# A change to a kernel

A Trainium2 kernel in raw Bass. Each change is traced through the code before it is run; then its result is given, and at the end why.

## The inputs

From the reference program:

~~~python
D_MODEL = 1024
BATCH = 1
SEQ = 512
DEPTH = 1
DEC_BATCH = 1
DEC_SEQ = 32
PAST_LEN = 256
CHUNK = 64
D_CONV = D_MODEL // 2
CONV_A_W = 3
D_SSD = D_MODEL // 2
SSD_HEAD_DIM = 64
SSD_HEADS = D_SSD // SSD_HEAD_DIM
SSD_GROUPS = 2
SSD_HPG = SSD_HEADS // SSD_GROUPS
SSD_STATE = 128
SSD_CONV_W = 4
XBC_DIM = D_SSD + 2 * SSD_GROUPS * SSD_STATE
IN_SIZES = (D_CONV, D_CONV, D_CONV, D_SSD, XBC_DIM, SSD_HEADS)
IN_DIM = sum(IN_SIZES)
D_MIX = D_CONV + D_SSD
N_MEM = 256
MEM_HEADS = 4
MEM_HEAD_DIM = D_MODEL // MEM_HEADS
D_ATT = MEM_HEADS * MEM_HEAD_DIM
PEER_HEADS = 8
N_KEYS = 128
N_EXPERTS = N_KEYS * N_KEYS
PEER_TOPK = 16
PEER_DK = 256
PEER_DK_HALF = PEER_DK // 2
PEER_BLOCK = 128
EPS = 1e-6
kernel_name = "hybrid_stream_conv_ssd_peer_step"
~~~

The reference program's inputs, by name, type and shape:

~~~text
x_prompt: float32 [1, 512, 1024]
x_sample: float32 [1, 32, 1024]
mem_prompt: float32 [1, 256, 1024]
cache_conv_a: float32 [1, 1, 2, 512]
cache_conv_ssd: float32 [1, 1, 3, 1024]
state_ssd: float32 [1, 1, 8, 64, 128]
cache_mem_k: float32 [1, 1, 256, 4, 256]
cache_mem_v: float32 [1, 1, 256, 4, 256]
ln_mix_w: float32 [1, 1024]
w_in: float32 [1, 1024, 3080]
conv_a_w: float32 [1, 3, 512]
conv_s_w: float32 [1, 4, 1024]
conv_s_b: float32 [1, 1024]
dt_bias: float32 [1, 8]
a_log: float32 [1, 8]
d_skip: float32 [1, 8]
ssd_norm_w: float32 [1, 512]
w_out: float32 [1, 1024, 1024]
ln_mem_w: float32 [1, 1024]
mem_norm_w: float32 [1, 1024]
w_mq: float32 [1, 1024, 1024]
w_mk: float32 [1, 1024, 1024]
w_mv: float32 [1, 1024, 1024]
w_mo: float32 [1, 1024, 1024]
ln_ffn_w: float32 [1, 1024]
w_pq: float32 [1, 1024, 2048]
sub_keys: float32 [1, 8, 2, 128, 128]
u_tab: float32 [1, 16384, 1024]
v_tab: float32 [1, 16384, 1024]
final_norm_w: float32 [1024]
~~~

## The kernel

This version passes the check below. Parts that the changes do not touch are left out, as marked.

~~~python
from contextlib import ExitStack
import numpy as np
import concourse.bass as bass
from concourse import mybir
ALU = mybir.AluOpType
ACT = mybir.ActivationFunctionType
AXX = mybir.AxisListType.X
F32 = mybir.dt.float32
U32 = mybir.dt.uint32
P = 128
D = 1024
DC = D // P
SEQ, SAM = 512, 32
NT = 5
NP = SEQ // P
DCONV, DSSD, XBC = 512, 512, 1024
HS, HP, NS = 8, 64, 128
NMEM, MH, MD = 256, 4, 256
PH, NK, TOPK = 8, 128, 16
EPS = 1e-6
NEG = -3.0e38
NB = 6
BW = 256
NW = 3
RA, RB = 4, 8
RD = 4
VE = 1
STEPS = NP * PH + 2
SM_MIX, SM_MEMN, SM_LMEM, SM_SSD, SM_CA, SM_CS, SM_CB, SM_HA, SM_HS = 0, 8, 16, 24, 28, 40, 72, 80, 88
SM_ROWS = 112
TG = [[0, 1], [2, 3, 4]]
NG = [2 * P, 2 * P + SAM]
QP4 = TOPK // 4
A_STEPS = 2 * PH
SHARED = A_STEPS - 1
def rows(t):
    return P if t < NP else SAM
def group(t):
    return int(t >= 2)
def dense(g):
    s = []
    if g == 0:
        s += [("const",)]
    s += [("norm", 0, t) for t in TG[g]]
    if g == 0:
        s += [("memn", 0), ("memn", 1)]
    s += [("in", g, b, m) for b in ("gc", "v", "gb", "x0") for m in range(4)]
    s += [("keep", g, "u"), ("keep", g, "x0")]
    s += [("ca", g, 0), ("ca", g, 1), ("in", g, "x1", 0), ("ca", g, 2), ("in", g, "x1", 1), ("ca", g, 3), ("cs", g, 0),
          ("in", g, "x1", 2), ("cs", g, 1), ("in", g, "x1", 3), ("dt", g), ("keep", g, "x1"), ("cs", g, 2)]
    z = [("z", g, q, t) for q in range(2) for t in TG[g]]
    for c in range(3, 8):
        s += z[:1] + [("cs", g, c)]
        z = z[1:]
    s += z
    kv = [("kv", kv, q, mt) for kv in range(2) for q in range(4) for mt in range(2)] if g == 0 else [("oc",)]
    for t in TG[g]:
        for part in ("s1", "s2", "s3", "s4"):
            s += [(part, t)] + kv[:2]
            kv = kv[2:]
        if t >= NP - 1:
            s += [("ho", t - NP + 1)]
    s += kv
    if g == 0:
        s += [("kt", 0, 0, q) for q in range(4)]
    s += [("o", g, q, t) for q in range(4) for t in TG[g]]
    s += [("norm", 1, t) for t in TG[g]]
    if g == 1:
        s += [("kt", 1, st, q) for st in range(2) for q in range(4)]
    s += [("q", g, m) for m in range(8)]
    for i, t in enumerate(TG[g]):
        s += [("a1", t)] + ([("a2", TG[g][i - 1])] if i else [])
    s += [("a2", TG[g][-1])]
    s += [("mo", g, q, t) for q in range(4) for t in TG[g]]
    s += [("norm", 2, t) for t in TG[g]]
    s += [("sk", g, q) for q in range(4)]
    s += [("pq", g, m) for m in range(16)]
    s += [("sc", t, b) for t in TG[g] for b in range(4)]
    return s
COST = {"norm": 1.6, "in": 3.8, "q": 3.8, "pq": 3.8, "z": 3.4, "o": 3.4, "mo": 3.4, "s1": 2, "s2": 2, "s3": 3, "s4": 1,
        "a1": 3.4, "a2": 3.8, "sc": 0.9, "kt": 0.4, "sk": 0.4, "ca": 1.5, "cs": 1.5}
def mix():
    gather = [x for i in range(A_STEPS) for x in [("g", i, k) for k in range(4)] + [("r", i)]]
    gather.insert(gather.index(("g", PH, 3)) + 1, ("leave", 0))
    gather.insert(gather.index(("r", PH + 1)) + 1, ("final", 0))
    slots = [x for x in gather if x[0] == "g" and x[1] < A_STEPS - 2]
    work, out, spent, k = dense(1), [], 0.0, 0
    total = sum(COST.get(w[0], 0.5) for w in work)
    for x in gather:
        out.append(x)
        if x in slots:
            k += 1
            while work and spent < total * k / len(slots):
                spent += COST.get(work[0][0], 0.5)
                out.append(work.pop(0))
    return out + work
DENSE0, MIX = dense(0), mix()
def jobs_of(seg):
    k = seg[0]
    if k == "const":
        return [("sm", "D"), ("hi", "D")]
    if k == "norm":
        return [(("xt", seg[1], seg[2], q), "A" if seg[1] == 2 else "D") for q in range(2)]
    if k == "memn":
        return [(("mt", seg[1], q), "D") for q in range(2)]
    if k == "in":
        _, g, b, m = seg
        return [(seg, "D" if b == "v" or (g == 0 and b[0] == "x" and m % 2) else "A")]
    if k in ("z", "kv", "q", "sk", "pq", "ho"):
        return [(seg, "A")]
    if k == "kt":
        return [(seg, "A" if seg[1] else "D")]
    if k == "sc":
        return [(seg, "A" if seg[2] % 2 or seg[1] >= 2 else "D")]
    if k in ("dt", "o", "mo", "oc"):
        return [(seg, "D")]
    if k == "s1":
        return [(("tx", seg[1]), "A"), (("tb", seg[1]), "A"), (("ac", seg[1]), "D"), (("cb", seg[1]), "D")]
    if k == "s2":
        return [(("ab", seg[1], 0), "A"), (("ab", seg[1], 1), "A")]
    if k == "s3":
        return [(("yo", seg[1]), "D"), (("yd", seg[1]), "D"), (("st", seg[1]), "D")]
    if k == "s4":
        return [(("yt", seg[1]), "D")]
    if k == "a1":
        return [(("s", seg[1], hp), "A") for hp in range(2)]
    if k == "a2":
        return [(("pt", seg[1], q), "A") for q in range(2)] + [(("ot", seg[1], q), "A") for q in range(2)]
    return []
JOBS = [j for seg in DENSE0 + MIX for j in jobs_of(seg)]
SEQN = {k: n for n, (k, _) in enumerate(JOBS)}
OWNER = dict(JOBS)
ORD = {}
for _own in "AD":
    for _i, _k in enumerate(k for k, o in JOBS if o == _own):
        ORD[_k] = _i
ROOTS = [s for s in DENSE0 + MIX if s[0] in ("norm", "memn", "s4", "leave")] + [("leave", t) for t in range(1, NT)]
SCALED = [s for s in ROOTS if s[0] != "leave"]
BLOCKS = []
for _g in range(2):
    _l = TG[_g][-1]
    BLOCKS += [("w_in", c + BW * h, ("in", _g, b, 2 * h + 1))
               for b, c in (("gc", 512), ("v", 1024), ("gb", 0), ("x0", 2048), ("x1", 2560)) for h in range(2)]
    BLOCKS += [("w_in", 1536 + BW * q, ("z", _g, q, _l)) for q in range(2)]
    if _g == 0:
        BLOCKS += [(w, BW * q, ("kv", kv, q, 1)) for kv, w in enumerate(("w_mk", "w_mv")) for q in range(4)]
    BLOCKS += [("w_out", BW * q, ("o", _g, q, _l)) for q in range(4)]
    BLOCKS += [("w_mq", BW * q, ("q", _g, 2 * q + 1)) for q in range(4)]
    BLOCKS += [("w_mo", BW * q, ("mo", _g, q, _l)) for q in range(4)]
    BLOCKS += [("w_pq", BW * q, ("pq", _g, 2 * q + 1)) for q in range(8)]
def pe_row(i, s):
    if isinstance(i, int) and i < SHARED:
        return i * (TOPK - QP4 * VE) + s // RA * (RA - VE) + s % RA
    return i * TOPK + (s - SHARED * QP4 * VE)
def dve_row(i, s):
    return i * QP4 * VE + s // RA * VE + s % RA - (RA - VE)
def on_dve(i, s):
    return isinstance(i, int) and i < SHARED and s % RA >= RA - VE
BLOCK_AT = {b: i for i, b in enumerate((w, c, k[1] if k[0] != "kv" else 0) for w, c, k in BLOCKS)}
TOPK_LINKS = 24
def build_program(nc, a, o):
    ctx = ExitStack()
    with ctx:
        def sb(name, shape, dt=F32):
            return ctx.enter_context(nc.sbuf_tensor(name, shape, dt))
        def sem(name):
            return ctx.enter_context(nc.semaphore(name))
        X = sb("X", [P, NT, D])
        XN = sb("XN", [P, NT, D])
        ident = sb("ident", [P, P])
        tri = sb("tri", [P, P])
        stk = sb("stk", [P, P])
        EPSC = sb("EPSC", [P, 1])
        iota_i = sb("iota_i", [P, TOPK], mybir.dt.int32)
        iota = sb("iota", [P, TOPK])
        SMR = sb("SMR", [SM_ROWS, P])
        SMT = sb("SMT", [P, SM_ROWS])
        G_FFN = sb("G_FFN", [P, D])
        G_FIN = sb("G_FIN", [P, D])
        VB = sb("VB", [P, 3 * HS])
        IDX = sb("IDX", [P, NT * P], U32)
        OC = sb("OC", [P, 64])
        OCT = sb("OCT", [64, P])
        HU = sb("HU", [P, 4, 2])
        HX = sb("HX", [P, 8, 3])
        DTV = sb("DTV", [P, 8, 3 * HS])
        WDT = sb("WDT", [P, DC, HS])
        E3 = sb("E3", [P, 3 * HS])
        EX = sb("EX", [P, 3 * HS])
        EA = sb("EA", [P, HS])
        SS = sb("SS", [P, 32])
        RS = sb("RS", [P, 32])
        MX = sb("MX", [P, 2 * MH])
        PSM = sb("PSM", [P, 4 * MH])
        HST = sb("HST", [P, 2, 512])
        BIG = sb("BIG", [P, 3 * DC * BW + 4096 + 2 * RA * D])
        PT_ = sb("PEER", [P, 2700])
        AR = sb("AR", [P, 15816])
        PSB = ctx.enter_context(nc.psum_tensor("PSB", [P, 8, 512], F32))
        def cut(mem, off, *shape):
            n = int(np.prod(shape))
            v = mem[:, off:off + n]
            if len(shape) == 2:
                v = v.rearrange("p (a b) -> p a b", a=shape[0])
            if len(shape) == 3:
                v = v.rearrange("p (a b c) -> p a b c", a=shape[0], b=shape[1])
            return v
        WB = cut(BIG, 0, NW, DC, BW)
        SCA = cut(BIG, 6144, 2, 2 * PH * NK)
        ring_a = cut(BIG, 10240, 2 * RA, D)
        UA, VA = ring_a[:, 0:RA], ring_a[:, RA:2 * RA]
        UB, VB_ = cut(BIG, 0, RB, D), ring_a
        LU, LG, LX = [2 + 256, 2 + 256 + 2 + SAM], [256, 256 + 2 + SAM], [3 + 256, 3 + 256 + 3 + SAM]
        XTg = [cut(AR, 0, DC, n) for n in NG]
        U = cut(AR, 2304, 4, LU[1])
        GB = cut(AR, 3472, 4, LG[1])
        XB = cut(AR, 4632, 8, LX[1])
        YBT = cut(AR, 6984, 4, NG[1])
        ZS = cut(AR, 8136, 3, 512)
        XTK = cut(AR, 9672, HS, HP)
        CT = cut(AR, 9672, 2, LX[1])
        XDT = cut(AR, 10184, HS, HP)
        XDD = cut(AR, 10696, HS, HP)
        BT = cut(AR, 11208, 256)
        CBM = cut(AR, 11464, 2, P)
        Y = cut(AR, 11720, HS, HP)
        T1 = cut(AR, 12232, HS, HP)
        DA = cut(AR, 12744, HS, P)
        LE = cut(AR, 13768, HS, P)
        HO = cut(AR, 14792, 2, 512)
        V0 = cut(BIG, 10240, 2, D)
        MEM = V0
        K0 = cut(BIG, 12288, 2, D)
        S0 = cut(BIG, 12288, 4, P)
        MT = cut(BIG, 14336, DC, NMEM)
        KT0 = cut(BIG, 6144, DC, NMEM)
        PR = cut(AR, 0, MH, NMEM)
        PT = cut(AR, 1024, 8, P)
        QTg = [cut(AR, 2304, DC, n) for n in NG]
        KB = [cut(AR, 2304, 2, D), cut(AR, 4608, 2, D)]
        VV = cut(AR, 6656, 2, 2, D)
        KTB = cut(AR, 10752, 2, DC, NMEM)
        QPg = [cut(AR, 2304, 16, n) for n in NG]
        SKT = cut(AR, 6912, 16, P)
        SK = cut(AR, 8960, 16, P)
        SCB = cut(AR, 8960, 3, 2 * PH * NK)
        g_ = [0]
        def take_(*shape, u=False):
            n = int(np.prod(shape))
            v = PT_[:, g_[0]:g_[0] + n]
            g_[0] += n
            if u:
                v = v.bitcast(U32)
            if len(shape) == 2:
                v = v.rearrange("p (a b) -> p a b", a=shape[0])
            return v
        DG = take_(RD, P)
        TS, TS2 = take_(2, P), take_(2, P)
        TV, TI = take_(2, TOPK), take_(2, TOPK, u=True)
        COF = take_(256)
        CO = COF.rearrange("p (a b) -> p a b", a=TOPK)
        CO2 = take_(256)
        CV, CP = take_(TOPK), take_(TOPK, u=True)
        CA = take_(2, TOPK, u=True)
        EQ, EQS = take_(2, TOPK * TOPK), take_(2, TOPK)
        LGS = take_(PH, TOPK)
        LGF = LGS.rearrange("p h k -> p (h k)")
        GS = take_(2, PH)
        GE, GSUM, GR = take_(2, TOPK), take_(2), take_(2)
        HID, GH, WT = take_(2, TOPK), take_(2, TOPK), take_(2, TOPK)
        IU, IV = take_(2, TOPK, u=True), take_(2, TOPK, u=True)
        assert g_[0] <= 2700, g_[0]
        x_in = [sem(f"x_in{t}") for t in range(NT)]
        small_in, vec_in, mem_in, state_in, wdt_in = map(sem, "small_in vec_in mem_in state_in wdt_in".split())
        kv_in, sk_in, gain_in = map(sem, "kv_in sk_in gain_in".split())
        w_in = [sem(f"w_in{i}") for i in range(NW)]
        const_step, const_ok = sem("const_step"), sem("const_ok")
        pe_done = sem("pe_done")
        ev = {"A": sem("act_drained"), "D": sem("dve_drained")}
        act_step, dve_step = sem("act_step"), sem("dve_step")
        root_done = sem("root_done")
        xs_done = sem("xs_done")
        conv_done, silu_done, kept = sem("conv_done"), sem("silu_done"), sem("kept")
        oc_done, outs = sem("oc_done"), sem("outs")
        sp_nx, sp_e, sp_u, sp_l, ea_done, dta_done = map(sem, "sp_nx sp_e sp_u sp_l ea_done dta_done".split())
        da_done, dec_done, ex_done, le_done, m_done, xdt_done, xdd_done, h_done, y_done = map(
            sem, "da_done dec_done ex_done le_done m_done xdt_done xdd_done h_done y_done".split())
        ya_done, mx_done, p_done = map(sem, "ya_done mx_done p_done".split())
        topk_step, topk_done, topk_s_done, lg_done, exp_done, gr_done = map(
            sem, "topk_step topk_done topk_s_done lg_done exp_done gr_done".split())
        lgs_done, exps_done, gates_step, gates_done, sc_clear = map(
            sem, "lgs_done exps_done gates_step gates_done sc_clear".split())
        idx_copied, relaid_x, relaid_i, relaid_g = map(sem, "idx_copied relaid_x relaid_i relaid_g".split())
# ... lines 294 to 299 left out
        def loc(t, gap=0):
            s0 = (t - TG[group(t)][0]) * P
            return slice(s0 + (gap if t == NP else 0), s0 + (gap if t == NP else 0) + rows(t))
        def segs(g, hist):
            first = (slice(0, 256), slice(hist, hist + 256))
            if g == 0:
                return [first]
            s0 = 256 + {0: 2, 2: 4, 3: 6}[hist]
            return [first, (slice(256, 256 + SAM), slice(s0, s0 + SAM))]
        def wait_job(eng, key):
            eng.wait_ge(pe_done, SEQN[key] + 1)
        def wait_drained(eng, key):
            eng.wait_ge(ev[OWNER[key]], ORD[key] + 1)
        def bank_of(key):
            return PSB[:, 2 + SEQN[key] % NB, :]
        def bc(ap, shape):
            return ap.broadcast_to(shape)
        def u_row(i, s):
            return UA[:, s % RA, :] if isinstance(i, int) and i < A_STEPS else UB[:, s % RB, :]
        def v_row(i, s):
            return VA[:, s % RA, :] if isinstance(i, int) and i < A_STEPS else VB_[:, s % RB, :]
        def v_row_used(eng, i, s):
            if on_dve(i, s):
                eng.wait_ge(v_added, dve_row(i, s) + 1)
            else:
                eng.wait_ge(v_used, pe_row(i, s) + 1)
        def dg_at(i, s):
            return pe_row(i, s) % RD if isinstance(i, int) else s % RD
        def landed(eng, ina, inb, i, s):
            if isinstance(i, int) and i < A_STEPS:
                eng.wait_ge(ina[s % RA], 16 * (i * (TOPK // RA) + s // RA + 1))
            else:
                eng.wait_ge(inb[s % RB], (i - A_STEPS) * (16 * TOPK // RB) + 16 * (s // RB + 1))
        def load_block(sp, i):
            name, col, _ = BLOCKS[i]
            sp.dma_start(WB[:, i % NW], a[name][0, :, col:col + BW].rearrange("(c p) n -> p c n", p=P)).then_inc(w_in[i % NW], 16)
        block = ctx.enter_context(nc.Block())
        @block.sync
        def _(sp):
# ... lines 339 to 354 left out
            for i, name in enumerate(("dt_bias", "a_log", "d_skip")):
                sp.dma_start(VB[:, i * HS:(i + 1) * HS], a[name].broadcast_to([P, HS])).then_inc(vec_in, 16)
            for i in range(NW, len(BLOCKS)):
                name, col, key = BLOCKS[i]
                if i == BLOCK_AT[("w_in", 1536, 0)]:
# ... lines 360 to 388 left out
                load_block(sp, i)
            sp.wait_ge(xs_done, SCALED.index(("norm", 2, NP)) + 1)
            for q in range(1, 4):
                sp.dma_start(XN[q * SAM:(q + 1) * SAM, NP, :], XN[0:SAM, NP, :]).then_inc(relaid_x, 16)
            yp = o["y_prompt"].rearrange("b (t p) d -> (b t) p d", p=P)
            def leave(t):
                sp.wait_ge(y_norm, t + 1)
                dst = yp[t] if t < NP else o["y_sample"].rearrange("b p d -> (b p) d")
                sp.dma_start(dst, XN[0:rows(t), t, :]).then_inc(y_out, 16)
# ... lines 398 to 411 left out
        def _(pool):
            n = [0]
            def link(ins):
                n[0] += 1
                ins.then_inc(const_step, 1)
                pool.wait_ge(const_step, n[0])
# ... lines 418 to 438 left out
            def fetch(dst, table, idx, arrived):
                pool.indirect_dma_start(out=dst, out_offset=None, in_=table,
                                        in_offset=bass.IndirectOffsetOnAxis(ap=idx, axis=0)).then_inc(arrived, 16)
            def take(buf, i, before):
                pool.sem_inc(pool_passed, 1)
                pool.tensor_copy(buf, IDX[:, bass.ds(i * TOPK, TOPK)]).then_inc(idx_copied, 1)
                pool.wait_ge(idx_copied, before + 1)
                pool.sem_inc(pool_passed, 1)
            def first_group(i):
                return isinstance(i, int) and i < A_STEPS
            def fetch_u(i, par, s):
                r = RA if first_group(i) else RB
                if not (isinstance(i, int) and (i == 0 or i == A_STEPS) and s < r):
                    pool.wait_ge(u_used, i * TOPK + (s - r + 1))
                    pool.sem_inc(pool_passed, 1)
                fetch(u_row(i, s), utab, IU[:, par, s:s + 1], (ua_in if first_group(i) else ub_in)[s % r])
            def fetch_v(i, par, s):
# ... lines 456 to 462 left out
                elif first_group(i):
                    if i or s >= RA:
                        v_row_used(pool, *((i, s - RA) if s >= RA else (i - 1, TOPK + s - RA)))
                        pool.sem_inc(pool_passed, 1)
# ... lines 467 to 470 left out
            def step(i, par, with_u=True):
                if with_u:
                    if isinstance(i, int) and i >= NP * PH - 1:
                        pool.wait_ge(relaid_i, 48)
                    else:
                        pool.wait_ge(topk_done, i + 2)
                    take(IU[:, 1 - par, :], i + 1, 1 + 2 * i)
                take(IV[:, par, :], i, (2 + 2 * i) if with_u else (1 + 2 * i))
                for s in range(TOPK):
                    if with_u:
                        fetch_u(i + 1, 1 - par, s)
                    fetch_v(i, par, s)
# ... lines 483 to 495 left out
        def _(pe):
            def open_job(key):
                n = SEQN[key]
                if n >= NB:
                    wait_drained(pe, JOBS[n - NB][0])
                return bank_of(key)
            def done(ins):
                ins.then_inc(pe_done, 1)
            def use_block(name, col, g):
                i = BLOCK_AT[(name, col, g)]
                pe.wait_ge(w_in[i % NW], 16 * (i // NW + 1))
                return WB[:, i % NW]
            def transposes(key, parts, n=P):
                b = open_job(key)
                for c, src in enumerate(parts):
                    k = src.shape[0]
                    last = pe.transpose(b[0:n, c * P:c * P + k], src, ident[0:k, 0:k])
                done(last)
            def feature_major(key, w, half, src, n):
                b = open_job(key)
                for c in range(DC):
                    last = pe.matmul(b[:, 0:n], w[:, c, half * P:(half + 1) * P], src[:, c, :], start=(c == 0), stop=(c == DC - 1))
                done(last)
            def token_major(key, w, n, lhs):
                b = open_job(key)
                for c in range(DC):
                    last = pe.matmul(b[0:n, 0:BW], lhs(c), w[:, c, :], start=(c == 0), stop=(c == DC - 1))
                done(last)
            def norm(ph, t):
                pe.wait_ge(xs_done, SCALED.index(("norm", ph, t)) + 1)
                for q in range(2):
                    transposes(("xt", ph, t, q), [XN[0:rows(t), t, (4 * q + c) * P:(4 * q + c + 1) * P] for c in range(4)])
            def const():
                pe.wait_ge(const_ok, 1)
                pe.wait_ge(small_in, 16 * 9)
                transposes("sm", [SMR[:, :]])
                pe.wait_ge(state_in, 16)
                transposes("hi", [S0[:, x, :] for x in range(4)])
            def memn(t):
                pe.wait_ge(xs_done, SCALED.index(("memn", t)) + 1)
                for q in range(2):
                    transposes(("mt", t, q), [MEM[:, t, (4 * q + c) * P:(4 * q + c + 1) * P] for c in range(4)])
            def in_(g, b, m):
                if b == "gc" and m == 0:
                    wait_drained(pe, ("xt", 0, TG[g][-1], 1))
                col = {"gc": 512, "v": 1024, "gb": 0, "x0": 2048, "x1": 2560}[b]
                w = use_block("w_in", col + BW * (m // 2), g)
                feature_major(("in", g, b, m), w, m % 2, XTg[g], NG[g])
            def dt(g):
                b = open_job(("dt", g))
                pe.wait_ge(wdt_in, 16)
                for i, t in enumerate(TG[g]):
                    for c in range(DC):
                        last = pe.matmul(b[0:rows(t), i * HS:(i + 1) * HS], XTg[g][:, c, loc(t)], WDT[:, c, :],
                                         start=(c == 0), stop=(c == DC - 1))
                done(last)
            def z(g, q, t):
                token_major(("z", g, q, t), use_block("w_in", 1536 + BW * q, g), rows(t), lambda c: XTg[g][:, c, loc(t)])
            def oc():
                pe.wait_ge(oc_done, 1)
                transposes(("oc",), [OC[:, :]], 64)
            def kv(k, q, mt):
                token_major(("kv", k, q, mt), use_block(("w_mk", "w_mv")[k], BW * q, 0), P, lambda c: MT[:, c, mt * P:(mt + 1) * P])
            def kt(g, st, q):
                if q == 0:
                    if g == 0:
                        wait_drained(pe, ("kv", 0, 3, 1))
                    else:
                        pe.wait_ge(kv_in, 16 * 4)
                src = K0 if g == 0 else KB[st]
                transposes(("kt", g, st, q), [src[:, mc, (2 * q + j) * P:(2 * q + j + 1) * P] for j in range(2) for mc in range(2)])
            def s1(t):
                if t == TG[group(t)][0]:
                    pe.wait_ge(silu_done, 8 * (group(t) + 1))
                    pe.wait_ge(dta_done, group(t) + 1)
                n, g = rows(t), group(t)
                cs, lt = loc(t, 3), t - TG[g][0]
                b = open_job(("tx", t))
                for c in range(4):
                    last = pe.transpose(b[0:n, c * P:(c + 1) * P], XB[:, c, cs], ident[:, :])
                done(last)
                b = open_job(("tb", t))
                for k in range(2):
                    last = pe.transpose(b[0:n, k * P:(k + 1) * P], XB[:, 4 + k, cs], ident[:, :])
                done(last)
                b = open_job(("ac", t))
                done(pe.matmul(b[0:n, 0:HS], tri[0:n, 0:n], DTV[0:n, 7, lt * HS:(lt + 1) * HS], start=True, stop=True))
                b = open_job(("cb", t))
                for k in range(2):
                    last = pe.matmul(b[0:n, k * P:k * P + n], XB[:, 4 + k, cs], XB[:, 6 + k, cs], start=True, stop=True)
                done(last)
            def s2(t):
                n = rows(t)
                pe.wait_ge(da_done, t + 1)
                for k in range(2):
                    b = open_job(("ab", t, k))
                    for h in range(4):
                        last = pe.matmul(b[:, h * P:h * P + n], DA[0:n, 4 * k + h, :], tri[0:n, 0:n], start=True, stop=True)
                    done(last)
            def s3(t):
                n, st, cs = rows(t), int(t == NP), loc(t, 3)
                b = open_job(("yo", t))
                if st:
# ... lines 599 to 603 left out
                for k in range(2):
                    last = pe.matmul(b[0:n, k * 256:(k + 1) * 256], XB[:, 6 + k, cs], HST[:, st, k * 256:(k + 1) * 256],
                                     start=True, stop=True)
                done(last)
# ... lines 608 to 619 left out
                done(last)
            def s4(t):
                pe.wait_ge(xs_done, SCALED.index(("s4", t)) + 1)
                transposes(("yt", t), [Y[0:rows(t), 2 * c:2 * c + 2, :] for c in range(4)])
            def ho(k):
                wait_drained(pe, ("st", NP - 1 + k))
                transposes(("ho", k), [HST[:, k, x * P:(x + 1) * P] for x in range(4)])
            def o_(g, q, t):
                if q == 0:
                    wait_drained(pe, ("yt", t))
                    pe.wait_ge(ya_done, 4 * (g + 1))
                token_major(("o", g, q, t), use_block("w_out", BW * q, g), rows(t),
                            lambda c: GB[:, c, loc(t, 2)] if c < 4 else YBT[:, c - 4, loc(t)])
            def q_(g, m):
                if m == 0:
                    wait_drained(pe, ("xt", 1, TG[g][-1], 1))
                feature_major(("q", g, m), use_block("w_mq", BW * (m // 2), g), m % 2, XTg[g], NG[g])
            def a1(t):
                g, n, st = group(t), rows(t), int(t == NP)
                if t == TG[g][0]:
                    wait_drained(pe, ("q", g, 7))
                    wait_drained(pe, ("kt", g, g, 3))
                kt_ = KT0 if g == 0 else KTB[:, st]
                for hp in range(2):
# ... lines 644 to 649 left out
                    done(last)
            def a2(t):
                g, n, st = group(t), rows(t), int(t == NP)
                v = V0 if g == 0 else VV[:, st]
# ... lines 654 to 659 left out
                for q in range(2):
# ... lines 661 to 666 left out
                    done(last)
            def mo(g, q, t):
                if q == 0:
                    wait_drained(pe, ("ot", t, 1))
                token_major(("mo", g, q, t), use_block("w_mo", BW * q, g), rows(t), lambda c: QTg[g][:, c, loc(t)])
            def sk(g, q):
                pe.wait_ge(sk_in, 16 * (g + 1))
                transposes(("sk", g, q), [SK[:, 4 * q + j, :] for j in range(4)])
            def pq(g, m):
                if m == 0:
                    wait_drained(pe, ("xt", 2, TG[g][-1], 1))
                feature_major(("pq", g, m), use_block("w_pq", BW * (m // 2), g), m % 2, XTg[g], NG[g])
            def sc(t, b4):
                g, n = group(t), rows(t)
                if b4 == 0:
                    wait_drained(pe, ("pq", g, 15))
                    wait_drained(pe, ("sk", g, 3))
                b = open_job(("sc", t, b4))
                for j in range(4):
                    last = pe.matmul(b[0:n, j * P:(j + 1) * P], QPg[g][:, 4 * b4 + j, loc(t)], SKT[:, 4 * b4 + j, :],
                                     start=True, stop=True)
                done(last)
            def residual_rows(t, **kw):
                n = rows(t)
                for hf in range(2):
                    last = pe.matmul(PSB[:, hf, :], ident[0:n, :], X[0:n, t, hf * 512:(hf + 1) * 512], skip_group_check=True, **kw)
                return last
            def open_tile(t):
                pe.wait_ge(tile_out, t)
                residual_rows(t, start=True, stop=False)
            def close_tile(t):
                pe.wait_ge(v_added, min((t + 1) * PH, SHARED) * QP4 * VE)
                residual_rows(t, start=False, stop=True).then_inc(tile_closed, 1)
# ... lines 700 to 712 left out
            def quarter(i, k):
                if i >= 1:
                    combine(i - 1, QP4 * k, QP4 * (k + 1))
                    if i == PH and k == 3:
                        close_tile(0)
            does = {"const": const, "norm": norm, "memn": memn, "in": in_, "dt": dt, "z": z, "oc": oc, "kv": kv, "kt": kt,
                    "s1": s1, "s2": s2, "s3": s3, "s4": s4, "ho": ho, "o": o_, "q": q_, "a1": a1, "a2": a2, "mo": mo,
                    "sk": sk, "pq": pq, "sc": sc, "g": quarter}
            for seg in DENSE0 + MIX:
                if seg[0] in does:
# ... lines 723 to 734 left out
        def _(act):
            def begin(key):
                wait_job(act, key)
                return bank_of(key)
            def drained(ins):
                ins.then_inc(ev["A"], 1)
            nstep = [0]
            def link(ins):
                nstep[0] += 1
                ins.then_inc(act_step, 1)
                act.wait_ge(act_step, nstep[0])
            def root_mean_square(key, junk, x, n, width):
                col = ROOTS.index(key)
                link(act.activation(junk, x, ACT.Square, scale=width ** -0.5, accum_out=SS[0:n, col:col + 1]))
                act.activation(SS[0:n, col:col + 1], SS[0:n, col:col + 1], ACT.Sqrt, bias=EPSC[0:n, :]).then_inc(root_done, 1)
            def norm(ph, t):
                n, g = rows(t), group(t)
                if ph == 0:
                    act.wait_ge(x_in[t], 16)
                else:
                    wait_drained(act, (("o", "mo")[ph - 1], g, 3, t))
                root_mean_square(("norm", ph, t), XN[0:n, t, :], X[0:n, t, :], n, D)
                if ph == 2:
                    for q in range(2):
                        b = begin(("xt", 2, t, q)).rearrange("p (c m) -> p c m", c=4)
                        drained(act.copy(XTg[g][:, 4 * q:4 * q + 4, loc(t)], b[:, :, 0:n]))
            def memn(t):
                act.wait_ge(mem_in, 16)
                wait_job(act, "hi")
                root_mean_square(("memn", t), K0[:, 1, :], MEM[:, t, :], P, D)
            def in_(g, b, m):
                if OWNER[("in", g, b, m)] == "D":
                    return
                dst, base, hist = {"gc": (U, 0, 2), "gb": (GB, 0, 0), "x0": (XB, 0, 3), "x1": (XB, 4, 3)}[b]
                ps = begin(("in", g, b, m))
                for s_, d_ in segs(g, hist):
                    last = act.copy(dst[:, base + m, d_], ps[:, s_])
                drained(last)
            def dt(g):
                w = HS * len(TG[g])
                act.wait_ge(sp_nx, g + 1)
                act.activation(DTV[:, 2, 0:w], DTV[:, 1, 0:w], ACT.Exp).then_inc(sp_e, 1)
                if g == 0:
                    act.wait_ge(vec_in, 48)
                    act.activation(EA[:, :], VB[:, HS:2 * HS], ACT.Exp).then_inc(ea_done, 1)
                act.wait_ge(sp_u, g + 1)
                act.activation(DTV[:, 4, 0:w], DTV[:, 3, 0:w], ACT.Ln).then_inc(sp_l, 1)
            def cs(g, c):
                ln = LX[g] - 3
                act.wait_ge(conv_done, 8 * g + c + 1)
                act.activation(XB[:, c, 0:ln], CT[:, c % 2, 0:ln], ACT.Silu, bias=SMT[:, SM_CB + c:SM_CB + c + 1]).then_inc(silu_done, 1)
            def z(g, q, t):
                b = begin(("z", g, q, t))
                drained(act.activation(ZS[0:rows(t), t - TG[g][0], q * BW:(q + 1) * BW], b[0:rows(t), 0:BW], ACT.Silu))
            def kv(k, q, mt):
                b = begin(("kv", k, q, mt))
                drained(act.copy((K0, V0)[k][:, mt, q * BW:(q + 1) * BW], b[:, 0:BW]))
            def s1(t):
                n = rows(t)
                if t:
                    act.wait_ge(y_done, t)
                b = begin(("tx", t))
                drained(act.copy(XTK[0:n], b[0:n, :].rearrange("p (h q) -> p h q", h=HS)))
                b = begin(("tb", t))
                drained(act.copy(BT[0:n, :], b[0:n, 0:256]))
            def s2(t):
                n = rows(t)
                wait_drained(act, ("ac", t))
# ... lines 803 to 812 left out
                act.activation(EX[:, :], E3[:, :], ACT.Exp).then_inc(ex_done, 1)
            def s4(t):
                n = rows(t)
                act.wait_ge(y_done, t + 1)
                root_mean_square(("s4", t), T1[0:n], Y[0:n], n, DSSD)
            def ho(k):
                drained(act.copy(HO[:, k, :], begin(("ho", k))))
            def kt(g, st, q):
                if g == 1:
                    if st == 0 and q == 0:
                        act.wait_ge(outs, 16 * 8)
                    b = begin(("kt", g, st, q)).rearrange("p (c m) -> p c m", c=2)
                    drained(act.copy(KTB[:, st, 2 * q:2 * q + 2, :], b))
            def q_(g, m):
                if g == 1 and m == 0:
                    wait_job(act, ("kt", 1, 1, 3))
                drained(act.copy(QTg[g][:, m, :], begin(("q", g, m))[:, 0:NG[g]]))
            def a1(t):
                n, o4 = rows(t), (t % 2) * MH
                if t != TG[group(t)][0]:
                    wait_job(act, ("pt", t - 1, 1))
                for hp in range(2):
# ... lines 835 to 841 left out
                    drained(last)
            def a2(t):
                g, n = group(t), rows(t)
                for q in range(2):
                    b = begin(("pt", t, q)).rearrange("p (c m) -> p c m", c=4)
                    drained(act.copy(PT[:, 4 * q:4 * q + 4, 0:n], b[:, :, 0:n]))
                for q in range(2):
                    b = begin(("ot", t, q)).rearrange("p (c m) -> p c m", c=4)
                    drained(act.copy(QTg[g][:, 4 * q:4 * q + 4, loc(t)], b[:, :, 0:n]))
            def sk(g, q):
                b = begin(("sk", g, q))
                drained(act.copy(SKT[:, 4 * q:4 * q + 4, :], b.rearrange("p (c m) -> p c m", c=4)))
            def pq(g, m):
                drained(act.copy(QPg[g][:, m, :], begin(("pq", g, m))[:, 0:NG[g]]))
            def sc(t, b4):
                if OWNER[("sc", t, b4)] == "D":
                    return
                if t == NP and b4 == 0:
                    act.wait_ge(sc_clear, 1)
                dst = SCA[:, t] if t < 2 else SCB[:, t - 2]
                b = begin(("sc", t, b4))
                drained(act.copy(dst[0:rows(t), b4 * 512:(b4 + 1) * 512], b[0:rows(t), :]))
            def gate_exp(i, par):
                act.wait_ge(lg_done, i + 1)
                act.activation(GE[:, par, :], GE[:, par, :], ACT.Exp, accum_out=GSUM[:, par:par + 1]).then_inc(exp_done, 1)
            def gelu(i, par):
                act.wait_ge(u_used, i * TOPK + TOPK)
                act.activation(GH[:, par, :], HID[:, par, :], ACT.Gelu).then_inc(gelu_done, 1)
            def diags(i, par, mat, s0=0, s1_=TOPK):
                if s0 == 0:
                    act.wait_ge(w_done, i + 1)
                for s in range(s0, s1_):
                    if on_dve(i, s):
                        continue
                    if not (isinstance(i, int) and pe_row(i, s) < RD):
                        act.wait_ge(v_used, pe_row(i, s) + (1 - RD))
                    act.activation(DG[:, dg_at(i, s), :], mat, ACT.Copy, scale=WT[:, par, s:s + 1]).then_inc(diag_done, 1)
            def leave(t):
                n = rows(t)
                if t < 2:
                    act.wait_ge(tile_closed, t + 1)
                else:
                    act.wait_ge(v_used, pe_row((t + 1) * PH if t < NP else STEPS, 0))
                for hf in range(2):
                    last = act.copy(X[0:n, t, hf * 512:(hf + 1) * 512], PSB[0:n, hf, :])
                last.then_inc(tile_out, 1)
                act.wait_ge(tile_out, t + 1)
                root_mean_square(("leave", t), XN[0:n, t, :], X[0:n, t, :], n, D)
            def quarter(i, k):
                if i == 0 and k == 0:
                    gate_exp(0, 0)
                    gate_exp(1, 1)
                if i >= 1:
                    diags(i - 1, (i - 1) % 2, ident[:, :], QP4 * k, QP4 * (k + 1))
            def rest(i):
                gelu(i, i % 2)
                gate_exp(i + 2, i % 2)
            act.wait_ge(const_ok, 1)
            does = {"norm": norm, "memn": memn, "in": in_, "dt": dt, "cs": cs, "z": z, "kv": kv, "s1": s1, "s2": s2, "s4": s4,
                    "ho": ho, "kt": kt, "q": q_, "a1": a1, "a2": a2, "sk": sk, "pq": pq, "sc": sc,
                    "g": quarter, "r": rest, "leave": leave}
            for seg in DENSE0 + MIX:
# ... lines 904 to 928 left out
        def _(dve):
            def begin(key):
                wait_job(dve, key)
                return bank_of(key)
            def drained(ins):
                ins.then_inc(ev["D"], 1)
            nstep = [0]
            def link(ins):
                nstep[0] += 1
                ins.then_inc(dve_step, 1)
                dve.wait_ge(dve_step, nstep[0])
            def inv_rms(key, n):
                col = ROOTS.index(key)
                dve.wait_ge(root_done, col + 1)
                link(dve.reciprocal(RS[0:n, col:col + 1], SS[0:n, col:col + 1]))
                return RS[0:n, col:col + 1]
            def scaled_drain(key, dst, col, n):
                b = begin(key).rearrange("p (c m) -> p c m", c=4)[:, :, 0:n]
                drained(dve.tensor_tensor(dst, b, bc(SMT[:, col:col + 4].unsqueeze(2), [P, 4, n]), ALU.mult))
            def const():
                b = begin("sm")
                drained(dve.tensor_copy(SMT[:, :], b[:, 0:SM_ROWS]))
                dve.wait_ge(ev["D"], 1)
                b = begin("hi")
                drained(dve.tensor_copy(HST[:, 1, :], b))
                dve.memset(HST[:, 0, :], 0.0).then_inc(h_done, 1)
            def norm(ph, t):
                n, g = rows(t), group(t)
                rs = inv_rms(("norm", ph, t), n)
                if ph == 2:
                    dve.wait_ge(gain_in, 32)
                    dve.scalar_tensor_tensor(out=XN[0:n, t, :], in0=X[0:n, t, :], scalar=rs, in1=G_FFN[0:n, :],
                                             op0=ALU.mult, op1=ALU.mult).then_inc(xs_done, 1)
                    return
                dve.tensor_scalar(XN[0:n, t, :], X[0:n, t, :], rs, None, ALU.mult).then_inc(xs_done, 1)
                for q in range(2):
                    scaled_drain(("xt", ph, t, q), XTg[g][:, 4 * q:4 * q + 4, loc(t)], (SM_MIX, SM_LMEM)[ph] + 4 * q, n)
            def memn(t):
                rs = inv_rms(("memn", t), P)
                dve.tensor_scalar(MEM[:, t, :], MEM[:, t, :], rs, None, ALU.mult).then_inc(xs_done, 1)
                for q in range(2):
                    scaled_drain(("mt", t, q), MT[:, 4 * q:4 * q + 4, t * P:(t + 1) * P], SM_MEMN + 4 * q, P)
# ... lines 971 to 995 left out
            def wait_block(g, b):
                for m in (2, 3):
                    wait_drained(dve, ("in", g, b, m))
            def keep(g, b):
# ... lines 1000 to 1011 left out
                else:
                    link(last)
            def ca(g, c):
                if c == 0:
                    wait_block(g, "gb")
                ln = LG[g]
                w = lambda k: SMT[:, SM_CA + 4 * k + c:SM_CA + 4 * k + c + 1]
                acc = CT[:, c % 2, 0:ln]
                link(dve.tensor_scalar(acc, U[:, c, 0:ln], w(0), None, ALU.mult))
                for k in (1, 2):
                    link(dve.scalar_tensor_tensor(out=acc, in0=U[:, c, k:k + ln], scalar=w(k), in1=acc, op0=ALU.mult, op1=ALU.add))
                dve.tensor_tensor(GB[:, c, 0:ln], GB[:, c, 0:ln], acc, ALU.mult).then_inc(ya_done, 1)
                dve.wait_ge(ya_done, 4 * g + c + 1)
            def cs(g, c):
                ln = LX[g] - 3
                w = lambda k: SMT[:, SM_CS + 8 * k + c:SM_CS + 8 * k + c + 1]
# ... lines 1028 to 1039 left out
            def dt(g):
                w, nt = HS * len(TG[g]), len(TG[g])
                r = lambda k: DTV[:, k, 0:w]
                b = begin(("dt", g))
# ... lines 1044 to 1070 left out
            def oc():
                drained(dve.tensor_copy(OCT[:, :], begin(("oc",))[0:64, 0:P]))
            def kt(g, st, q):
                if g == 0:
                    b = begin(("kt", g, st, q)).rearrange("p (c m) -> p c m", c=2)
                    drained(dve.tensor_copy(KT0[:, 2 * q:2 * q + 2, :], b))
            def s1(t):
                n, g = rows(t), group(t)
                lt = t - TG[g][0]
                dve.tensor_copy(DA[0:n], bc(DTV[0:n, 7, lt * HS:(lt + 1) * HS].unsqueeze(2), [n, HS, P])).then_inc(da_done, 1)
                b = begin(("ac", t))
                drained(dve.tensor_copy(E3[0:n, 0:HS], b[0:n, 0:HS]))
                b = begin(("cb", t)).rearrange("p (g l) -> p g l", g=4)
                drained(dve.tensor_tensor(CBM[0:n, :, 0:n], b[0:n, 0:2, 0:n], bc(tri[0:n, 0:n].unsqueeze(1), [n, 2, n]), ALU.mult))
                wait_drained(dve, ("tx", t))
                dve.tensor_tensor(XDT[0:n], XTK[0:n], bc(DTV[0:n, 6, lt * HS:(lt + 1) * HS].unsqueeze(2), [n, HS, HP]),
                                  ALU.mult).then_inc(xdt_done, 1)
            def s2(t):
                n = rows(t)
                wait_drained(dve, ("ab", t, 1))
# ... lines 1091 to 1099 left out
                dve.tensor_tensor(XDD[0:n], XDT[0:n], bc(EX[0:n, 2 * HS:].unsqueeze(2), [n, HS, HP]), ALU.mult).then_inc(xdd_done, 1)
            def s3(t):
                n, g, st = rows(t), group(t), int(t == NP)
                lt = t - TG[g][0]
# ... lines 1104 to 1115 left out
                dve.tensor_tensor(Y[0:n], Y[0:n], ZS[0:n, lt, :].rearrange("p (h q) -> p h q", h=HS), ALU.mult).then_inc(y_done, 1)
            def s4(t):
                n = rows(t)
                rs = inv_rms(("s4", t), n)
                dve.wait_ge(y_done, t + 1)
                dve.tensor_scalar(Y[0:n], Y[0:n], rs, None, ALU.mult).then_inc(xs_done, 1)
                scaled_drain(("yt", t), YBT[:, :, loc(t)], SM_SSD, n)
            def residual(kind):
                def add(g, q, t):
                    n = rows(t)
                    b = begin((kind, g, q, t))
                    xs = X[0:n, t, q * BW:(q + 1) * BW]
                    drained(dve.tensor_tensor(xs, b[0:n, 0:BW], xs, ALU.add))
                return add
            def a1(t):
                n, o4 = rows(t), (t % 2) * MH
                for hp in range(2):
                    b = begin(("s", t, hp)).rearrange("p (h m) -> p h m", h=2)
                    mx = MX[0:n, o4 + 2 * hp:o4 + 2 * hp + 2]
                    link(dve.tensor_reduce(mx, b[0:n], AXX, ALU.max))
                    dve.tensor_scalar(mx, mx, -MD ** -0.5, None, ALU.mult).then_inc(mx_done, 1)
                wait_drained(dve, ("s", t, 1))
                rc = PSM[0:n, 2 * MH + o4:2 * MH + o4 + MH]
                link(dve.reciprocal(rc, PSM[0:n, o4:o4 + MH]))
                dve.tensor_tensor(PR[0:n], PR[0:n], bc(rc.unsqueeze(2), [n, MH, NMEM]), ALU.mult).then_inc(p_done, 1)
            def sc(t, b4):
                if t == NP and b4 == 0:
                    wait_job(dve, ("pq", 1, 15))
                    wait_job(dve, ("sk", 1, 3))
                    dve.memset(SCB[:, 2, :], 0.0).then_inc(sc_clear, 1)
                if OWNER[("sc", t, b4)] == "D":
                    b = begin(("sc", t, b4))
                    drained(dve.tensor_copy(SCA[:, t, b4 * 512:(b4 + 1) * 512], b))
            def routing(call, src, idx_at, finished):
                base = call * TOPK_LINKS
                k = [0]
                def also(ins):
                    k[0] += 1
                    ins.then_inc(topk_step, 1)
                def sync(plain=False):
                    dve.wait_ge(topk_step, base + k[0])
                    if not plain and not isinstance(base, int):
                        dve.sem_inc(dve_passed, 1)
                def keys():
                    also(dve.tensor_copy(TS[:, :, :].rearrange("p a b -> p (a b)"), src))
                    sync()
                    for h in range(2):
                        also(dve.max(TV[:, h, 0:8], TS[:, h, :]))
                    sync()
                    for h in range(2):
                        also(dve.max_index(TI[:, h, 0:8], TV[:, h, 0:8], TS[:, h, :]))
                        also(dve.match_replace(TS2[:, h, :], TV[:, h, 0:8], TS[:, h, :], NEG))
                def keys2():
                    sync()
                    for h in range(2):
                        also(dve.max(TV[:, h, 8:16], TS2[:, h, :]))
                    sync()
                    for h in range(2):
                        also(dve.max_index(TI[:, h, 8:16], TV[:, h, 8:16], TS2[:, h, :]))
                    also(dve.tensor_tensor(CO, bc(TV[:, 0, :].unsqueeze(2), [P, TOPK, TOPK]), bc(TV[:, 1:2, :], [P, TOPK, TOPK]), ALU.add))
                    sync()
                    also(dve.max(CV[:, 0:8], COF))
                def pairs():
                    sync()
                    also(dve.max_index(CP[:, 0:8], CV[:, 0:8], COF))
                    also(dve.match_replace(CO2, CV[:, 0:8], COF, NEG))
                    sync()
                    also(dve.max(CV[:, 8:16], CO2))
                    sync()
                    also(dve.max_index(CP[:, 8:16], CV[:, 8:16], CO2))
                    sync(plain=True)
                    also(dve.tensor_scalar(CA[:, 0, :], CP, 4, None, ALU.logical_shift_right))
                    also(dve.tensor_scalar(CA[:, 1, :], CP, 15, None, ALU.bitwise_and))
# ... lines 1189 to 1204 left out
            def scores(i):
                if isinstance(i, int) and i < A_STEPS:
                    return SCA.rearrange("p t k -> p (t k)")[:, i * 256:(i + 1) * 256]
                return SCB.rearrange("p t k -> p (t k)")[:, bass.ds((i - A_STEPS) * 256, 256)]
            def route(i, call):
                return routing(call, scores(i), i * TOPK, topk_done)
            def logits(i, par):
                if not (isinstance(i, int) and i < 2):
                    dve.wait_ge(w_done, i - 1)
                dve.tensor_scalar(GE[:, par, :], CV, CV[:, 0:1], None, ALU.subtract).then_inc(lg_done, 1)
            def dots(i, par, x, s0=0, s1_=TOPK):
                for s in range(s0, s1_):
                    landed(dve, ua_in, ub_in, i, s)
                    u = u_row(i, s)
                    dve.tensor_tensor_reduce(u, u, x, 1.0, 0.0, ALU.mult, ALU.add, HID[:, par, s:s + 1]).then_inc(u_used, 1)
            def gated(i, par):
                if isinstance(i, int) and 2 <= i < A_STEPS + 2:
                    dve.wait_ge(v_added, min(i - 1, SHARED) * QP4 * VE)
                dve.wait_ge(exp_done, i + 1)
                dve.reciprocal(GR[:, par:par + 1], GSUM[:, par:par + 1]).then_inc(gr_done, 1)
                dve.wait_ge(gr_done, i + 1)
                dve.wait_ge(gelu_done, i + 1)
                dve.scalar_tensor_tensor(out=WT[:, par, :], in0=GE[:, par, :], scalar=GR[:, par:par + 1], in1=GH[:, par, :],
                                         op0=ALU.mult, op1=ALU.mult).then_inc(w_done, 1)
            def add_rows(i, s0=0, s1_=TOPK):
                for s in range(s0, s1_):
                    if on_dve(i, s):
                        landed(dve, va_in, vb_in, i, s)
                        dve.wait_ge(w_done, i + 1)
                        if dve_row(i, s):
                            dve.wait_ge(v_added, dve_row(i, s))
                        x = X[:, i // PH, :]
                        dve.scalar_tensor_tensor(out=x, in0=v_row(i, s), scalar=WT[:, i % 2, s:s + 1], in1=x, op0=ALU.mult,
                                                 op1=ALU.add).then_inc(v_added, 1)
            def final(t):
                n = rows(t)
                rs = inv_rms(("leave", t), n)
                dve.scalar_tensor_tensor(out=XN[0:n, t, :], in0=X[0:n, t, :], scalar=rs, in1=G_FIN[0:n, :],
                                         op0=ALU.mult, op1=ALU.mult).then_inc(y_norm, 1)
            pieces = {}
            def quarter(i, k):
# ... lines 1246 to 1252 left out
                if k == 0:
                    if i + 2 == A_STEPS:
                        for own in "AD":
                            last_sc = [("sc", t, b) for t in TG[1] for b in range(4) if OWNER[("sc", t, b)] == own]
                            if last_sc:
                                wait_drained(dve, last_sc[-1])
                    if i == 0:
                        for b4 in range(4):
                            wait_drained(dve, ("sc", 1, b4))
                    pieces[i] = route(i + 2, i + 2)
                pieces[i][k]()
                if i >= 1:
                    add_rows(i - 1, QP4 * k, QP4 * (k + 1))
            def rest(i):
                gated(i, i % 2)
                dve.wait_ge(w_done, i + 1)
                logits(i + 2, i % 2)
            def ready_scores():
                for b4 in range(4):
                    wait_drained(dve, ("sc", 0, b4))
            does = {"const": const, "norm": norm, "memn": memn, "in": in_, "keep": keep, "ca": ca, "cs": cs, "dt": dt, "oc": oc,
                    "kt": kt, "s1": s1, "s2": s2, "s3": s3, "s4": s4, "o": residual("o"), "a1": a1, "mo": residual("mo"),
                    "sc": sc, "g": quarter, "r": rest, "final": final}
            for seg in DENSE0:
                if seg[0] in does:
# ... lines 1278 to 1283 left out
            def sample_route(p):
                for f in routing(first_call + 3 * (p - A_STEPS // 2) + 1,
                                 SCB.rearrange("p t k -> p (t k)")[:, bass.ds((p - A_STEPS // 2) * 256 + 2 * 2048, 256)],
                                 (p - A_STEPS // 2) * TOPK + NP * P, topk_s_done):
                    f()
                dve.tensor_scalar(LGF[:, bass.ds((p - A_STEPS // 2) * TOPK, TOPK)], CV, CV[:, 0:1], None, ALU.subtract).then_inc(lgs_done, 1)
            def pair(j, t):
                for par in range(2):
                    i = 2 * j + par
                    dots(i, par, XN[:, t, :])
                    for f in route(i + 2, first_call + 3 * (j - A_STEPS // 2) + 2 * par):
                        f()
                    gated(i, par)
                    logits(i + 2, par)
                    if par == 0:
                        sample_route(j)
# ... lines 1300 to 1330 left out
_INS = ["x_prompt", "x_sample", "mem_prompt", "cache_conv_a", "cache_conv_ssd", "state_ssd", "cache_mem_k", "cache_mem_v",
# ... lines 1332 to 1334 left out
_OUTS = [("y_prompt", (1, 512, 1024)), ("y_sample", (1, 32, 1024)), ("ca_p", (1, 1, 2, 512)), ("cs_p", (1, 1, 3, 1024)),
         ("st_p", (1, 1, 8, 64, 128)), ("mk", (1, 1, 256, 4, 256)), ("mv", (1, 1, 256, 4, 256)),
         ("ca_s", (1, 1, 2, 512)), ("cs_s", (1, 1, 3, 1024)), ("st_s", (1, 1, 8, 64, 128))]
def kernel(**inputs):
# ... lines 1339 to 1344 left out
    for name in _INS:
        arr = _np.ascontiguousarray(inputs[name])
        arrays[f"in_{name}"] = arr
        ins[name] = nc.dram_tensor(f"in_{name}", arr.shape, _mybir.dt.from_np(arr.dtype), kind="ExternalInput").ap()
    for name, shape in _OUTS:
        outs[name] = nc.dram_tensor(f"out_{name}", shape, _mybir.dt.float32, kind="ExternalOutput").ap()
# ... lines 1351 to 1354 left out
~~~

## The check

Each version is built for the chip and then run in the instruction-level simulator with its race detector on. The run must end, and the outputs must be finite and agree with the reference within bounds. A version can fail by a data race, a semaphore race, a deadlock, NaN or inf, wrong values, a read of memory that it has not written, or a refusal by the build. The simulator fills memory that was never written with NaN and refuses most reads of bytes that still belong to an earlier tile. The race detector takes semaphore waits and drains, with what follows from them, as order. Queue order serves between TensorE's matmuls and transposes, except in the row-tile case below; on another engine it does not order a compute instruction's write after an earlier compute instruction's read, whatever the distance. It also counts as data races, when nothing orders them, two engines on one PSUM bank and 32-partition quadrant, reads included; two matmuls from different row tiles of one tiling mode into one bank and quadrant; and two Pool instructions in which different Q7 cores both read or both write the same 16 partitions, the cores being counted from each operand's start partition. A wait on an engine's compute instruction covers its earlier compute instructions. Most reads of SBUF or PSUM bytes last written under another tensor's name are refused, padding included.

## Change 1, to the kernel above

~~~diff
--- before.py
+++ after.py
@@ -77,8 +77,8 @@
     s += [("pq", g, m) for m in range(16)]
     s += [("sc", t, b) for t in TG[g] for b in range(4)]
     return s
-COST = {"norm": 1.6, "in": 3.8, "q": 3.8, "pq": 3.8, "z": 3.4, "o": 3.4, "mo": 3.4, "s1": 2, "s2": 2, "s3": 3, "s4": 1,
-        "a1": 3.4, "a2": 3.8, "sc": 0.9, "kt": 0.4, "sk": 0.4, "ca": 1.5, "cs": 1.5}
+COST = {"norm": 1.6, "in": 3.8, "q": 3.8, "pq": 3.8, "z": 3.4, "o": 3.4, "mo": 3.4, "s1": 4, "s2": 4, "s3": 5, "s4": 2,
+        "a1": 6, "a2": 7, "sc": 0.9, "kt": 0.4, "sk": 0.4, "ca": 1.5, "cs": 1.5}
 def mix():
     gather = [x for i in range(A_STEPS) for x in [("g", i, k) for k in range(4)] + [("r", i)]]
     gather.insert(gather.index(("g", PH, 3)) + 1, ("leave", 0))
~~~

### Trace

1. One hunk. `COST` changes six weights: s1 2→4, s2 2→4, s3 3→5, s4 1→2, a1 3.4→6, a2 3.8→7. Only `mix()` reads `COST`. It touches no instruction, buffer, shape or bank formula, only the places where `dense(1)` segments fall among the gather items of `MIX`. Derived names: `JOBS`, `SEQN`, `ORD`, `ROOTS`, `SCALED`.

2. Totals for `dense(1)`. Old: norm 14.4, in 76, keep 1.5, ca 6, cs 12, dt 0.5, z 20.4, s-parts 24, oc and ho 1.5, o 40.8, kt 3.2, q 30.4, a1 10.2, a2 11.4, mo 40.8, sk 1.6, pq 60.8, sc 10.8, giving 366.3. New: s-parts 45, a1 18, a2 21, giving 404.7. There are 14×4 = 56 slots, so the budget per slot goes from 6.54 to 7.23.

3. Trips of `while work and spent < total * k / len(slots)`.
 - k=1: the new limit of 7.23 takes three norms (4.8) and one `in` (8.6). The old limit took the same four.
 - k=36, at g(8,3): the limit is 260.2. Work through `q` sums to 246.9, a1(2) 252.9, a1(3) 258.9, a2(2) 265.9; it stops after a2(2). Old: limit 235.5, a1(3) 232.7, a2(2) 236.5; the same stop.
 - k=40, at g(9,3): the limit is 289.1; a1(4), a2(3), a2(4) and one `mo` fit (289.3). The old weights had five `mo` by there.
 - k=56: the limit is the total. Before the last `sc` the sum is about 0.9 short, far beyond float rounding, so the list empties at g(13,3).

4. Does any job change bank or number? `jobs_of` returns `[]` for g, r, leave and final, and `work.pop(0)` keeps dense order. `JOBS` is therefore identical, as are `2 + SEQN[key] % NB` and each `ev` count.

5. Do root columns shift? `ROOTS` includes ("leave", 0), which is placed after g(8,3). By step 3 it still falls after all phase-1 norms and before phase-2 norms, so even its column stays. A shift would also have been consistent: ACT increments `root_done` in `MIX` order and DVE waits `col + 1` from the same list. There are 27 roots for 32 columns.

6. Can a gather item now precede data it needs? g(14,0) on DVE does `wait_drained(dve, last_sc[-1])` for group 1, since `i + 2 == A_STEPS`. Every `sc` lies at or before g(13,3) on PE and ACT, so the wait is satisfiable. Route 15, the last reader of SCA, is issued in g(13). g(0,0) waits on sc(1,*), which is in `DENSE0`.

7. Can the new interleave close a cycle? PE, ACT and DVE walk the same `MIX`; printed dense waits point to the same or earlier segments. Quarter i on PE needs diags from ACT's quarter i and w from `rest(i-1)`; `rest(i)` on ACT needs `u_used` from quarter i and `lg_done` from DVE's `rest(i)`. In the interleaved steps, the printed Pool lines wait for other engines on `topk_done`, `u_used`, `v_used` or `v_added`, all gather products. SP's block loads follow dense jobs whose order is unchanged. `combine` and parts of SP are partly left out; nothing printed makes them depend on a cost.

8. Does moving gather pieces away from a dense gap expose a same-engine write after read? The recurrent dense pairs carry their own order: ACT `s1` has `act.wait_ge(y_done, t)`, and a1 has `wait_job(act, ("pt", t - 1, 1))` before PR is rewritten. T1 is covered by DVE's `root_done` wait in `s4`. In `DENSE0` these segments run with no gather between them. Group-1 pieces carry theirs too: the SCB memset waits on pq 15 and sk 3, and KTB waits `outs`.

9. The reverse: does gather lean on dense waits? g(14) and g(15) already run with no dense work among them. TS and CV rewrites sit behind `sync()` waits on `topk_step`, which cover earlier DVE work. The visible DG write waits `v_used`; WT waits `v_added`.

10. Do moved dense accesses meet gather memory? Group-1 dense rows use X and XN tiles 2 to 4, while steps 0 to 15 use tiles 0 and 1. Job banks are 2 to 7; the residual tile uses 0 and 1. UB overlaps WB, yet its first fetch belongs to step 16. That needs `topk_done >= 17`, from route 16, which follows the drained `sc` and so the last use of every weight block. `final(0)` follows `root_done` of leave 0, whatever number of `mo` lie between.

11. Weighing: no fault is found in the printed lines. The riskiest access is the UB gather into WB's bytes behind the compressed tail, closed by `wait_drained(dve, last_sc[-1])`. Hidden lines of `routing`, `combine` and SP leave a small doubt about an accidental ordering. The forecast is a pass, with only the schedule altered.

Verdict before the run: it passes the check (chance of passing: 93 in 100).

### Result

The version deadlocked.

~~~text
DeadlockException: Deadlock detected!
simulate(): machine quiescent with 25 timeline(s) still parked — deadlock:
  core 0 I-11637: parked on SemWait { wait: SyncWait { sync_type: semaphore, id: 119, ant_name: Some("act_drained"), wait_mode: sem_ge_imm, wait_value: Some(144), wait_reg: None }, receive_overhead_ns: 7 }
  core 0 I-1739: parked on SemWait { wait: SyncWait { sync_type: semaphore, id: 187, ant_name: Some("u_used"), wait_mode: sem_ge_imm, wait_value: Some(141), wait_reg: None }, receive_overhead_ns: 8 }
  core 0 I-219: parked on SemWait { wait: SyncWait { sync_type: semaphore, id: 118, ant_name: Some("pe_done"), wait_mode: sem_ge_imm, wait_value: Some(268), wait_reg: None }, receive_overhead_ns: 0 }
[cut]
~~~

## Trying a fix

By job count, act_drained 144 is s(3,1), for which DVE `a1(3)` waits. u_used 141 is Pool's `fetch_u(9, ...)`, s=0. pe_done 268 is mo(1,0,4), likely SP's block wait. The list is cut. Slot 35's limit is 404.7*35/56=252.94, just above the 252.9 after a1(2), so the COST lines put a1(3) before g(8,3), and a2(2) after it. ACT `a1(3)` waits on pt(2,1), which PE issues in a2(2). PE first combines step 7 in g(8,3), likely waiting for diagonals that ACT makes only after a1(3). Slot 37's limit 267.39 likewise splits a1(4) (271.9) from a2(3). A repair can keep each a1 with the a2 its wait needs. Doing so in `mix` keeps the weights and covers both pairs.

~~~diff
--- before.py
+++ after.py
@@ -91,5 +91,5 @@
         if x in slots:
             k += 1
-            while work and spent < total * k / len(slots):
+            while work and (spent < total * k / len(slots) or (out[-1][0] == "a1" and work[0][0] == "a2")):
                 spent += COST.get(work[0][0], 0.5)
                 out.append(work.pop(0))
~~~

Slot 35 now takes a1(2), a1(3) and a2(2), reaching 265.9; slot 37 takes a1(4) and a2(3), reaching 278.9. No quarter stands inside either pair, so PE can issue the transposes for which ACT waits. Dense order, job numbers and root columns stay, and slot 56 still empties the list. The later waits printed point to earlier or the same segments. The remaining risk is a left-out SP or `combine` wait after this point, which is small. Chance of passing: 90 in 100.

The patched version passed the check.

The pass confirms that the cycle is gone; a chip did not run the patched version. The clause cures the fault, giving up only the even budget in slots 35 and 37. The a1(4) split was not tested alone. `combine` and the SP wait were guesses at left-out lines. The try's "PE first combines step 7 in g(8,3)" is wrong if read as the start of that work: `quarter` calls `combine` for step 7 from g(8,0) on, and g(8,3) holds only its last quarter. The forecast's "point to earlier or the same segments" is false of a1(4): its wait on pt(3,1) points forward to a2(3).

## Why change 1 failed

The rule comes from the code: where a wait points to a later segment, no item between may make the producing engine wait, directly or through another engine, for work that the waiting engine does only after that wait. Printed lines show the block without `combine`: `close_tile(0)` in g(8,3) waits for `v_added` 32, whose last row DVE adds behind its own a1(3). The old weights kept both pairs whole, in slots 36 and 37. A chip would hang too; the Trainium skill's page on debugging hangs lists unsatisfiable waits as a cause.

The trace in hindsight. Step 7 went wrong: "printed dense waits point to the same or earlier segments". ACT's a1 waits for `("pt", t - 1, 1)`, and `dense` puts a2(t-1) after a1(t), so this wait points forward. Step 8 even quoted the line, as protection for PR, without asking where PE issues that job.

Step 3 sampled k=36 and noted that the loop stops after a2(2), which is right, but skipped k=35, which admits a1(3) after a1(2) but not a2(2). It called k=36 "the same stop", yet the old weights took a1(3) and a2(2) together there. It also skipped k=37, which stops after a1(4). Walking 34 to 38 and setting PE's `close_tile(0)` beside DVE's order would have shown the cycle in printed lines.

Step 11's forecast of a pass falls with this. The totals 366.3 and 404.7, and the unchanged job order of step 4, hold on recount.

To carry over. When a change moves the points at which one instruction stream is cut into another, list the waits that point to a later segment of the stream and compute every cut near them, not samples. A blocking item that lands between such a wait and its producer can deadlock.
